# A change to a kernel

A Trainium2 kernel in raw Bass. Each change is traced through the code before it is run; then its result is given, and at the end why.

## The inputs

From the reference program:

~~~python
D_MODEL = 1024
BATCH = 1
SEQ = 512
DEPTH = 2
DEC_BATCH = 1
DEC_SEQ = 32
PAST_LEN = 256
CHUNK = 64
Q_BLOCK = 128
N_MEM = 256
MEM_HEADS = 4
MEM_HEAD = D_MODEL // MEM_HEADS
MEM_SCALE = MEM_HEAD ** -0.5
RG_WIDTH = D_MODEL // 4
RG_BLOCKS = 4
RG_BLOCK = RG_WIDTH // RG_BLOCKS
CONV_W = 4
LRU_C = 8.0
RW_HEADS = 4
RW_HEAD = 64
RW_WIDTH = RW_HEADS * RW_HEAD
RW_DECAY_LORA = 32
RW_A_LORA = 32
RW_G_LORA = 64
RW_IN = 3 * RW_WIDTH + RW_DECAY_LORA + RW_A_LORA + RW_G_LORA
RW_SPLITS = [RW_WIDTH, 2 * RW_WIDTH, 3 * RW_WIDTH, 3 * RW_WIDTH + RW_DECAY_LORA,
             3 * RW_WIDTH + RW_DECAY_LORA + RW_A_LORA]
GN_EPS = 64e-5
L2_EPS = 1e-12
MLA_HEADS = 8
QK_NOPE = 64
QK_ROPE = 32
V_HEAD = 64
Q_LORA = 256
KV_LORA = 128
MLA_IN = Q_LORA + KV_LORA + QK_ROPE
MLA_WIDTH = MLA_HEADS * V_HEAD
MLA_SCALE = (QK_NOPE + QK_ROPE) ** -0.5
ROPE_BASE = 10000.0
MIX_IN = 2 * RG_WIDTH + RW_IN + MLA_IN
MIX_SPLITS = [RG_WIDTH, 2 * RG_WIDTH, 2 * RG_WIDTH + RW_IN]
EPS = 1e-6
~~~

The reference program's inputs, by name, type and shape:

~~~text
x_prompt: float32 [1, 512, 1024]
x_sample: float32 [1, 32, 1024]
state_rg_conv: float32 [2, 1, 3, 256]
state_rg_h: float32 [2, 1, 256]
state_rw_shift: float32 [2, 1, 896]
state_rw_wkv: float32 [2, 1, 4, 64, 64]
cache_mla_ckv: float32 [2, 1, 256, 128]
cache_mla_krope: float32 [2, 1, 256, 32]
cache_mem_k: float32 [2, 1, 256, 4, 256]
cache_mem_v: float32 [2, 1, 256, 4, 256]
mem_prompt: float32 [1, 256, 1024]
norm_mix: float32 [2, 1024]
w_in: float32 [2, 1024, 1824]
rg_conv_w: float32 [2, 4, 256]
rg_conv_b: float32 [2, 256]
rg_wa: float32 [2, 4, 64, 64]
rg_ba: float32 [2, 256]
rg_wx: float32 [2, 4, 64, 64]
rg_bx: float32 [2, 256]
rg_lambda: float32 [2, 256]
rw_mu: float32 [2, 896]
rw_w0: float32 [2, 256]
rw_w2: float32 [2, 32, 256]
rw_a0: float32 [2, 256]
rw_a2: float32 [2, 32, 256]
rw_g2: float32 [2, 64, 256]
rw_k_k: float32 [2, 256]
rw_k_a: float32 [2, 256]
rw_r_k: float32 [2, 4, 64]
rw_gn_w: float32 [2, 256]
rw_gn_b: float32 [2, 256]
mla_q_norm: float32 [2, 256]
mla_kv_norm: float32 [2, 128]
mla_w_uq: float32 [2, 256, 8, 96]
mla_w_uk: float32 [2, 128, 8, 64]
mla_w_uv: float32 [2, 128, 8, 64]
w_out: float32 [2, 1024, 1024]
norm_mem: float32 [2, 1024]
norm_mem_kv: float32 [2, 1024]
mem_w_q: float32 [2, 1024, 4, 256]
mem_w_k: float32 [2, 1024, 4, 256]
mem_w_v: float32 [2, 1024, 4, 256]
mem_w_o: float32 [2, 4, 256, 1024]
norm_ffn: float32 [2, 1024]
ffn_w1: float32 [2, 1024, 4096]
ffn_w2: float32 [2, 4096, 1024]
norm_final: float32 [1024]
~~~

## The kernel

This version passes the check below. Parts that the changes do not touch are left out, as marked.

~~~python
import numpy as np
import concourse.bass as bass
from concourse import mybir
from contextlib import ExitStack
DEPTH, SEQ, DEC, PAST, D = 2, 512, 32, 256, 1024
T = SEQ + DEC
HALF_T = T // 2
KT = D // 128
MEM, MHEADS = 256, 4
RG_COLS, CONV = 2, 4
RGW = (CONV - 1) + SEQ + (CONV - 1) + DEC
XCW = RGW - (CONV - 1)
# ... lines 13 to 16 left out
GRP = 128
# ... lines 18 to 20 left out
HEADS, NOPE, ROPE = 8, 64, 32
# ... lines 22 to 24 left out
KEYS = T + PAST
# ... lines 26 to 73 left out
UNIT_LIST = DENSE + FFN
NU = len(UNIT_LIST)
UNIT = {u: i for i, u in enumerate(UNIT_LIST)}
def _loads():
    loads = []
    for st, i in UNIT_LIST:
# ... lines 80 to 89 left out
def _placed():
    half, freed, parity, owner, at_, normal = [], [], [], [-1] * HALVES, 0, 0
    for n in range(DEPTH * NU):
        wide = UNIT_LIST[n % NU][0] != "f1"
# ... lines 94 to 103 left out
HALF, FREED, PARITY = _placed()
BEFORE = [max((m for m in range(n) if PARITY[m] == PARITY[n]), default=None) for n in range(DEPTH * NU)]
FIRST_UNITS = [0, 1] + [l * NU + UNIT[("out", i)] for l in range(DEPTH) for i in range(2)]
SPLITS_AT = {}
for _u in range(DEPTH * NU):
    if _u not in FIRST_UNITS:
        SPLITS_AT.setdefault(FREED[_u] + 1, []).append(_u)
EVAC_ENGINE = {st: "act" if st in ("mk", "mv") else "dve" for st, _ in UNIT_LIST}
EVACUATED = [t for t in UNIT_LIST if t[0] != "f1" and (t[0] != "mv" or t[1] % 2)]
EVAC_PER_LAYER = {e: sum(EVAC_ENGINE[t[0]] == e for t in EVACUATED) for e in ("act", "dve")}
def evac_value(layer, unit):
    eng = EVAC_ENGINE[UNIT_LIST[unit][0]]
    return eng, layer * EVAC_PER_LAYER[eng] + sum(
        EVAC_ENGINE[t[0]] == eng and t in EVACUATED for t in UNIT_LIST[:unit + 1])
# ... lines 118 to 121 left out
NORM_PARTS = [(0, 2 * GRP), (2 * GRP, T)]
NORM_UNITS = (34, 35, 36)
OUT_ROWS = (0, 1, 4, 5, 6, 7, 2, 3)
# ... lines 125 to 157 left out
def _rec_steps():
# ... lines 159 to 168 left out
    lanes[1], first = lanes[1][alone:], lanes[1][:alone]
    slots = [("factor", 0, i) for i in range(FACTOR_STEPS)] + first
# ... lines 171 to 188 left out
PER_LAYER = {
    "sq_ready": 24, "sq_added": 21, "rms_sum": 3, "rms_rstd": 3, "h_hi": 32, "h_ready": 32,
# ... lines 191 to 203 left out
    "gn_sum": 4, "gn_mean": 2, "gn_sq": 2, "gn_var": 1, "gn_ln": 1, "gn_rstd": 2, "g_out": 2, "gn_gated": 2, "rw_y": 2,
# ... lines 205 to 208 left out
    "a_score": 40, "a_max": 40, "a_exp": 40, "a_norm": 40, "a_T": 40, "a_T_out": 40, "a_pv": 20, "a_o": 20,
# ... lines 210 to 212 left out
def build(nc, wall, lw_d, vec_d, cst_d, x_d, mem_d, mks_d, mvs_d, outs):
# ... lines 214 to 218 left out
    with ctx:
# ... lines 220 to 236 left out
        xT, hT, ring, lw, vec, derv, cst, rs, stat, last_rows, mrs = carve(
            0, ARENA, xT=(8, T), hT=(8, T), ring=(RING, 8, 128), lw=(NLW,), vec=(DEPTH, NV), derv=(DEPTH, 12),
            cst=(NCST,), rs=(T,), stat=(64,), last_rows=(30,), mrs=(MEM,))
        FIX = col["end"]
        hL = place("hL", col["hT"], [128, 8, T], F32R)
        hH = place("hH", FIX, [128, 8, T], F32R)
# ... lines 243 to 245 left out
        xs, kk, cq, ckv, kr, rg, gate, raw, ell, bneg, aq, ak, aP, aPT = carve(
            MIX, ARENA, xs=(RWT, FR), kk=(2, FR), cq=(2, T), ckv=(T,), kr=(T,), rg=(2, RGW), gate=(2, T),
# ... lines 248 to 252 left out
        aqL = place("aqL", col["hT"], [128, 2, T], F32R)
# ... lines 254 to 258 left out
        k_others, = carve(col["rg"] + 792, col["gate"] + 64, k_others=(KEYS - SEQ,))
# ... lines 260 to 270 left out
        S, = carve(col["end"], MIX, S=(3, 2, CH))
        ctx1 = carve(col["ell"], col["aq"], **{n + "1": v for n, v in one.items()})
        rstd_early, = carve(col["end"], col["aq"], rstd_early=(2, 2 * GRP))
        ctx1 += carve(col["rg"], col["gate"] + 64, TK1=(3, 256), decay=(NCH, 2))
# ... lines 275 to 277 left out
        yrw = hT[:, 2:4, :]
# ... lines 279 to 297 left out
        hid, hidL, hidH = (hT, hid_odd), (hL, hidL_odd), (hH, hidH_odd)
        PS = ctx.enter_context(nc.psum_tensor("PS", [128, 8 * 512], F32))
        def C(name, a, b, rows=slice(0, 128)):
            return cst[rows, CST[name] + a:CST[name] + b]
        def V(l, name, i=0):
            return vec[:, l, VEC[name] + i:VEC[name] + i + 1]
        def W(name, a, b, rows=slice(0, 128)):
            return lw[rows, LW[name] + a:LW[name] + b]
# ... lines 306 to 317 left out
        def Q(q, n=T):
            return PS[:, q * 1024 + 512 - (n + 1) // 2:q * 1024 + 512 - (n + 1) // 2 + n]
# ... lines 320 to 328 left out
        pe_done = sem("pe_done")
        w_hi, w_lo = sem("w_hi"), sem("w_lo")
        evac = {"act": sem("evac_act"), "dve": sem("evac_dve")}
# ... lines 332 to 339 left out
        before = dict(sq_ready=8, sq_added=7, rms_sum=1, rms_rstd=1)
        def at(l, name, i=1):
            return before.get(name, 0) + l * PER_LAYER[name] + i
        def tile_no(l, st, i=0):
            return l * NU + UNIT[(st, i)]
        def load_no(l, st, i):
            return l * NT + LOAD[(st, i)]
        def raw_slot(n):
            l, (st, i) = n // NU, UNIT_LIST[n % NU]
# ... lines 349 to 353 left out
        def wait_raw_read(e, m):
            l, (st, i) = m // NT, LOADS[m % NT]
            if st != "f1":
                e.wait_ge(w_lo, tile_no(l, st, i) + 1)
            elif i % 2:
                e.wait_ge(w_lo, tile_no(l, st, 7 * (i // 2) + M4) + 1)
            else:
                e.wait_ge(w_lo, tile_no(l, st, 7 * (i // 2) + M2) + 1)
                e.wait_ge(s["comb"], at(l, "comb", 4 * (i // 2 - PLAIN) + 4))
        def up_source(l, q, j):
            first, second = load_no(l, "f1", 2 * q), load_no(l, "f1", 2 * q + 1)
            return {M1: raw_half(first, 0), M5: sums[:, 0, :], M6: sums[:, 1, :], M2: raw_half(first, 1),
                    M7: raw_half(second, 0), M4: raw_half(second, 1), M3: sums[:, 1, :]}[j]
        def weights_of(n, k):
            return [p[:, HALF[n] + k // 4, 128 * (k % 4):128 * (k % 4) + 128] for p in (wH, wL)]
        def up_banks(l, q):
            a, b = (2 * PARITY[tile_no(l, "fp", i)] for i in (2 * PLAIN - 2, 2 * PLAIN - 1))
# ... lines 371 to 379 left out
        def wait_tile(e, l, st, i):
            e.wait_ge(pe_done, tile_no(l, st, i) + 1)
        def wait_evac(e, l, st, i):
            eng, v = evac_value(l, UNIT[(st, i)])
            e.wait_ge(evac[eng], v)
# ... lines 385 to 405 left out
        def wait_bank(e, l, use):
# ... lines 407 to 414 left out
            elif kind == "w":
                e.wait_ge(s["a_o"], at(l, "a_o", weighed_no(n)))
            elif kind == "g":
                name = ("gn_mean", "gn_var", "gn_gated")[n]
# ... lines 419 to 421 left out
            else:
                e.wait_ge(s["k_out"], at(l, "k_out", 2 * (n // 4) + n % 4 - 1))
                e.wait_ge(s["k_kept"], at(l, "k_kept", n // 4 + n % 4 - 1))
        def weave(recurrence, attention):
            for turn in TURNS:
                next(recurrence if turn == "r" else attention, None)
            for program in (recurrence, attention):
                for _ in program:
                    pass
        def weighed(n):
            return bank(5, 0, n)
        def crossed(x, a=0, b=256):
            return bank(7, 256 * x + a, 256 * x + b)
        def two_banks(x, a, b, rows=slice(0, 128)):
            return PS[rows, 1024 * x:1024 * x + 1024].rearrange("p (h n) -> p h n", h=2)[:, :, a:b]
        def slot_of_out(l, i):
            return load_no(l, "out", i) % RING
        def cqH(l, k):
            return ringR[:, slot_of_out(l, k), 0:T]
        def uqH(l, h):
            return pair(ringR[:, slot_of_out(l, h % 2), T:T + 256])
        def uq(w, h):
            return w[:, LW["uq"]:LW["uq"] + 2 * HEADS * 128].rearrange("p (k h n) -> p k h n", k=2, h=HEADS)[:, :, h, :]
        def akL(l, j):
            return akL1[:, :] if j else ringR[:, slot_of_out(l, 2), 0:KEYS]
# ... lines 447 to 453 stand in the diff
        def nth(kind, g, b=0):
            mine = [step for step in REC_STEPS if step[0] == kind]
            return mine.index((kind, g, b)) + 1
        def live(g):
            return slice(0, 64 * len(chunks_of(g)))
        def far(g):
            return slice(0, 128) if len(chunks_of(g)) == 2 else rows_of[1]
        def frames(g, c):
            return slice(GRP * g + CH * c, GRP * g + CH * c + CH)
        def mem_bank(n):
            return 7 if n < 13 else n - 9
        def in_turn(*programs):
            left = list(programs)
            while left:
                left = [p for p in left if next(p, "end") != "end"]
        def values_bank(l, i):
            return 6 if i // 2 % 2 else 2 * PARITY[tile_no(l, "mv")]
        block = ctx.enter_context(nc.Block())
        @block.sync
        def _(e):
            def load(n):
                if n >= RING:
                    wait_raw_read(e, n - RING)
                l, (st, i) = n // NT, LOADS[n % NT]
                if st == "out" and i < 2:
                    e.wait_ge(s["q_mm"], at(l, "q_mm", 2 * HEADS))
# ... lines 480 to 491 left out
            for k in range(8):
                e.wait_ge(y_ready, k + 1)
                e.dma_start(outs["y_out"][:, k, :], hT[:, k, :]).then_inc(stored["y"], 16)
            e.wait_ge(stored["y"], 16 * 8)
        @block.gpsimd
        def _(e):
            def put(kind, out, src):
                e.dma_start(out, src).then_inc(stored[kind], 16)
            def add_squares(r, first=1, last=7):
                for k in range(first, last + 1):
# ... lines 502 to 509 left out
            def combine(l, q, i):
                first, second = load_no(l, "f1", 2 * q), load_no(l, "f1", 2 * q + 1)
                done = lambda p, j: e.wait_ge(w_lo, tile_no(l, "f1", 7 * p + j) + 1)
# ... lines 513 to 518 left out
                elif i == 1:
                    e.wait_ge(s["comb"], at(l, "comb", 4 * (q - PLAIN) + 1))
                    wait_load(e, first)
                    if q > PLAIN:
                        done(q - 1, M3)
                    e.tensor_tensor(sums[:, 1, :], sums[:, 0, :], raw_half(first, 0), ALU.subtract)\
                        .then_inc(s["comb"], 1)
                elif i == 2:
                    e.tensor_tensor(raw_half(second, 0), raw_half(first, 0), raw_half(second, 0), ALU.subtract)\
                        .then_inc(s["comb"], 1)
                else:
                    done(q, M6)
                    e.tensor_tensor(sums[:, 1, :], raw_half(first, 1), sums[:, 1, :], ALU.subtract)\
                        .then_inc(s["comb"], 1)
            load_small(0)
            for l in range(DEPTH):
                if l:
                    e.wait_ge(pe_done, l * NU)
# ... lines 537 to 597 left out
        def _(e):
            def mm(out, a, b, start=True, stop=True):
                return e.matmul(out, lhsT=a, rhs=b, start=start, stop=stop)
            def halves(out, a, b, start=True, stop=True, n=T):
# ... lines 602 to 604 left out
            def rms(r):
                e.wait_ge(s["sq_added"], 7 * (r + 1))
                halves(Q(2), ones, sq[:, 0, :]).then_inc(s["rms_sum"], 1)
            def three(product, out, a, b, first, last):
                product(out, a[0], b[0], first, False)
                product(out, a[0], b[1], False, False)
                return product(out, a[1], b[0], False, last)
            def beside_in(l, i):
                if i == 0:
                    rms(3 * l)
                elif i in (2, 3):
# ... lines 616 to 622 left out
                    rows = slice(32 * m, 32 * m + 32)
                    for t in range(2):
                        halves(Q(2 + t), W("low", 128 * t, 128 * t + 128, rows), xs[rows, 6, 0:T])\
                            .then_inc(s["low_z"], 1)
                elif i in (4, 5):
# ... lines 628 to 632 left out
                    for t in range(2):
                        halves(Q(2 + t, XCW), W(("wa", "wx")[i - 4], 128 * t, 128 * t + 128), xc[:, t, :],
                               n=XCW).then_inc(s["rg_z"], 1)
                elif i == 6:
                    e.wait_ge(s["kk_sq"], at(l, "kk_sq"))
                    e.wait_ge(s["rg_gates"], at(l, "rg_gates"))
                    for t in range(2):
                        halves(Q(2 + t), bones, e1[:, t, :]).then_inc(s["kk_sum"], 1)
                elif i == 12:
                    e.wait_ge(s["kk_rstd"], at(l, "kk_rstd"))
                    e.wait_ge(s["lat_sq"], at(l, "lat_sq"))
                    for t in range(2):
                        halves(Q(2), ones, lat_sq[:, t, :], t == 0, t == 1)
                    halves(Q(3), ones, lat_sq[:, 2, :]).then_inc(s["lat_sum"], 1)
                elif i == 13:
                    e.wait_ge(s["rk_ready"], at(l, "rk_ready"))
                    e.wait_ge(s["lat_rstd"], at(l, "lat_rstd"))
                    for t in range(2):
                        halves(Q(2 + t), bones, e2[:, t, :]).then_inc(s["rk_sum"], 1)
            def dense(*args, **kw):
                for _ in dense_steps(*args, **kw):
                    pass
            def mem_product(l, i, k):
                n = tile_no(l, "mo", i)
                if k == 0:
                    e.wait_ge(w_lo, n + 1)
                    eng, v = evac_value(BEFORE[n] // NU, BEFORE[n] % NU)
                    e.wait_ge(evac[eng], v)
                e.wait_ge(s["h_ready"], at(l, "h_ready", 24 + k + 1))
                last = three(halves, Q(PARITY[n]), weights_of(n, k),
                             [p[:, k, :] for p in (hH, hL)], k == 0, k == 7)
                if k == 7:
                    last.then_inc(pe_done, 1)
            def dense_steps(l, st, one=None, h_from=0, first=0):
                for i in range(first, {"in": N_IN}.get(st, 8)) if one is None else (one,):
                    n = tile_no(l, st, i)
                    e.wait_ge(w_lo, n + 1)
                    if BEFORE[n] is not None:
                        eng, v = evac_value(BEFORE[n] // NU, BEFORE[n] % NU)
# ... lines 672 to 680 stand in the diff
                        for m in range(2):
                            for k in range(4 * (i % 2), 4 * (i % 2) + 4):
                                last = three(mm, bank(values_bank(l, i) + m, 0, 256),
                                             [p[:, k, 128 * m:128 * m + 128] for p in (memH, memL)],
                                             [p[:, k % 4, :] for p in w], k == 0, k == 7)
                        last.then_inc(pe_done, 1)
                        continue
                    for j in range(8):
                        k = OUT_ROWS[j] if st == "out" else j
                        w = weights_of(n, k)
                        if st == "mk":
                            last = three(mm, bank(2 * PARITY[n], 0, MEM), w, [p[:, k, :] for p in (memH, memL)],
                                         k == 0, k == 7)
                        elif st == "f2":
                            last = three(halves, out, w, [p[i // 8 % 2][:, k, :] for p in (hidH, hidL)],
                                         k == 0, k == 7)
                        else:
                            if i == 0 and st != "mo":
                                e.wait_ge(s["h_ready"], at(l, "h_ready", h_from + j + 1))
                            last = three(halves, out, w, [p[:, k, :] for p in (hH, hL)], j == 0, j == 7)
                        if j == 7:
                            last.then_inc(pe_done, 1)
# ... lines 703 to 713 stand in the diff
                e.wait_ge(w_lo, n + 1)
                sevens = q - PLAIN
                if j == M1:
                    if q < 4:
                        wait_evac(e, l, "fp", q)
                    elif q > 4:
                        e.wait_ge(s["f_c21"], at(l, "f_c21", sevens))
                elif j == M5:
                    if q > 4:
                        e.wait_ge(s["f_c12"], at(l, "f_c12", sevens))
                elif j == M2:
                    if q == PLAIN:
                        wait_evac(e, l, "fp", 2 * PLAIN - 1)
                    elif q > 3:
                        e.wait_ge(s["f_c11"], at(l, "f_c11", sevens))
                elif j == M6:
                    e.wait_ge(s["f_a1"], at(l, "f_a1", sevens + 1))
                elif j == M7:
                    e.wait_ge(s["f_u2"], at(l, "f_u2", sevens + 1))
                elif j == M4:
                    e.wait_ge(s["f_u3"], at(l, "f_u3", sevens + 1))
                else:
                    e.wait_ge(s["f_c22"], at(l, "f_c22", sevens + 1))
                out = up_bank(l, q, {M5: 1, M3: 1, M2: 2}.get(j, 0))
                opens = j in (M1, M5, M2)
                if q == PLAIN and j in (M5, M6, M7, M4):
# ... lines 740 to 746 left out
                last.then_inc(pe_done, 1)
            def up_plain(l, i):
                n = tile_no(l, "fp", i)
                e.wait_ge(w_lo, n + 1)
                eng, v = evac_value(BEFORE[n] // NU, BEFORE[n] % NU)
                e.wait_ge(evac[eng], v)
                out = Q(PARITY[n])
                for k in range(8):
# ... lines 755 to 758 left out
                    w, x = weights_of(n, k), up_rows(k)
# ... lines 760 to 763 left out
                last.then_inc(pe_done, 1)
            e.wait_ge(cst_ld, 16)
            for l in range(DEPTH):
                dense(l, "in", h_from=0)
# ... lines 768 to 923 left out
                def norm_sum(i):
                    a, b = NORM_PARTS[i]
# ... lines 926 to 938 left out
                def norm_gate(i):
                    a, b = NORM_PARTS[i]
# ... lines 941 to 948 left out
                def project(n):
# ... lines 950 to 953 left out
                    if p < 2:
                        e.wait_ge(s["uq_lo"], at(l, "uq_lo", h + 1))
                        for k in range(2):
                            last = three(mm, o[:, 0:b - a], [uqH(l, h)[:, k, :], uq(lwL, h)[:, k, :]],
# ... lines 958 to 965 left out
                def score(u):
# ... lines 967 to 974 left out
                    if b < 4:
                        o, q, keys, rows = bank(bank_of(("s", u)), 0, 128 * b + 128), slice(128 * b, 128 * b + 128), \
                            slice(0, 128 * b + 128), slice(0, MKD)
                    else:
                        o, q, keys, rows = bank(bank_of(("s", u)), 0, KEYS - SEQ)[0:DEC, :], slice(SEQ, T), \
                            slice(SEQ, KEYS), slice(0, QKD)
                    mm(o, aqH[rows, j, q], akH[rows, j, keys], True, False)
# ... lines 982 to 1027 left out
                            weigh(u - 2)
                        yield
                        if h + 1 < HEADS and b < (2 if h % 2 == 0 else 4):
                            project(4 * (h + 1) + b)
                        if u in NORM_UNITS:
                            norm_early(NORM_UNITS.index(u))
                        if u:
                            turn(u - 1)
                        yield
                    turn(len(UNITS) - 1)
                    weigh(len(UNITS) - 2)
                    yield
                    weigh(len(UNITS) - 1)
                e.wait_ge(lw_rest, 16 * (l + 1))
                e.wait_ge(s["ckv_n"], at(l, "ckv_n"))
                e.wait_ge(s["bonus"], at(l, "bonus", 2))
                for kind, n in USES[:FIRST - 2]:
                    if kind == "p":
                        project(n)
                        continue
                    src = ckv[:, 128 * n:128 * n + (128 if n < 4 else DEC)] if n < 5 else \
                        W("ckv", 128 * (n - 5), 128 * (n - 4))
                    wait_bank(e, l, ("v", n))
                    mm(bank(bank_of(("v", n)))[0:src.shape[-1], :], src, W("uv", 0, 512)).then_inc(s["v_mm"], 1)
                wait_evac(e, l, "in", N_IN - 1)
                weave(recurrence(), attention())
# ... lines 1054 to 1060 stand in the diff
                def attention_mem():
                    for kind, n in MEM_STEPS:
                        if kind == "score":
                            u, (h, b) = n, MUNITS[n]
                            if u == 0:
                                wait_evac(e, l, "mv", 7)
                                e.wait_ge(mem_ld, 32 * (l + 1))
                            if b == 0:
                                wait_evac(e, l, "mq", 2 * h + 1)
                            if u >= 2:
                                e.wait_ge(s["m_exp"], at(l, "m_exp", u - 1))
                            m = 128 if b < 4 else DEC
                            keys = mkp if b < 4 else mks
                            for j in range(2):
                                last = mm(bank(4 + u % 2, 0, MEM)[0:m, :], mq[:, 2 * h + j, 128 * b:128 * b + m],
                                          keys[:, 2 * h + j, :], j == 0, j == 1)
                            last.then_inc(s["m_score"], 1)
                        elif kind == "turn":
                            u, m = n, 128 if MUNITS[n][1] < 4 else DEC
                            e.wait_ge(s["m_norm"], at(l, "m_norm", u + 1))
                            if u:
                                e.wait_ge(s["m_T_out"], at(l, "m_T_out", u))
                            for j in range(2):
                                last = e.transpose(bank(6, 128 * j, 128 * j + m),
                                                   mP[0:m, u % 2, 128 * j:128 * j + 128], ident[0:m, 0:m])
                            last.then_inc(s["m_T"], 1)
# ... lines 1087 to 1099 left out
                def mem_dense():
                    yield from dense_steps(l, "mq", h_from=16)
# ... lines 1102 to 1109 left out
                dense(l, "mo", first=2)
                for st, i in FFN:
# ... lines 1112 to 1115 left out
                    else:
                        dense(l, "f2", i)
            rms(3 * DEPTH)
        @block.scalar
        def _(e):
# ... lines 1121 to 1128 left out
            def split(n):
                l, (st, i) = n // NU, UNIT_LIST[n % NU]
                if st == "f1":
                    q, j = i // 7, i % 7
                    if j in (M5, M6, M7, M3):
                        e.wait_ge(s["comb"], at(l, "comb", 4 * (q - PLAIN) + (M5, M6, M7, M3).index(j) + 1))
                    else:
                        wait_load(e, load_no(l, "f1", 2 * q + (j == M4)))
                else:
                    wait_load(e, load_no(l, st, i))
                if FREED[n] >= 0:
                    e.wait_ge(pe_done, FREED[n] + 1)
                if st == "f1":
                    act(wH[:, HALF[n], :], up_source(l, q, j), ACT.Copy).then_inc(w_hi, 1)
                else:
                    act(wH[:, HALF[n]:HALF[n] + 2, :].rearrange("p a b -> p (a b)"),
                        ring[:, load_no(l, st, i) % RING].rearrange("p a b -> p (a b)"), ACT.Copy).then_inc(w_hi, 1)
            def ahead(l, st, i):
                for n in SPLITS_AT.get(tile_no(l, st, i), ()):
                    split(n)
# ... lines 1149 to 1154 left out
            def rstd(r):
                e.wait_ge(s["rms_sum"], r + 1)
                link(act(rs, Q(2), ACT.Ln, scale=1.0 / D, bias=K(C_EPS)))
                act(rs, rs, ACT.Exp, scale=-0.5).then_inc(s["rms_rstd"], 1)
            def scaled_hi(l, gain, k):
                act(hH[:, k, :], xT[:, k, :], ACT.Copy, scale=V(l, gain, k)).then_inc(s["h_hi"], 1)
            def mixed_hi(src, k):
                act(hH[:, k, :], src[:, k, :], ACT.Copy).then_inc(s["h_hi"], 1)
            e.wait_ge(vec_ld, 16)
            for k in range(8):
                e.wait_ge(x_ld[k // 2], 16)
                if k in (1, 7):
                    split(k // 7)
# ... lines 1168 to 1171 left out
            for l in range(DEPTH):
# ... lines 1173 to 1179 left out
                for i in range(N_IN):
# ... lines 1181 to 1189 left out
                    elif i in (3, 4):
                        if l == 0 and i == 3:
                            e.wait_ge(setup_vec, 1)
                        for t in range(2 * i - 6, 2 * i - 4):
                            e.wait_ge(s["low_z"], at(l, "low_z", t + 1))
                            act((ell if t < 2 else bneg)[:, t % 2, 0:T], Q(2 + t % 2), ACT.Tanh, scale=0.5,
                                bias=derv[:, l, 4 + t:5 + t]).then_inc(s["low_gate"], 1)
                    elif i == 5:
                        for t in range(2):
                            e.wait_ge(s["rg_z"], at(l, "rg_z", t + 1))
                            act(ra[:, t, :], Q(2 + t, XCW), ACT.Tanh, scale=0.5, bias=derv[:, l, t:t + 1])\
                                .then_inc(s["rg_a"], 1)
                    elif i == 6:
                        e.wait_ge(s["kk_raw"], at(l, "kk_raw"))
                        act(e1, kk[:, :, 0:T], ACT.Square).then_inc(s["kk_sq"], 1)
                        for t in range(2):
                            e.wait_ge(s["rg_z"], at(l, "rg_z", t + 3))
                            last = act(rix[:, t, :], Q(2 + t, XCW), ACT.Tanh, scale=0.5, bias=derv[:, l, 2 + t:3 + t])
# ... lines 1208 to 1216 left out
                    elif i == 7:
                        for t in range(2):
                            e.wait_ge(s["kk_sum"], at(l, "kk_sum", t + 1))
                            last = act(e1[:, t, :], Q(2 + t), ACT.Ln, bias=K(C_L2))
# ... lines 1221 to 1235 left out
                    elif i == 13:
                        e.wait_ge(s["lat_sum"], at(l, "lat_sum"))
                        act(lat_r[:, 0, :], Q(2), ACT.Ln, scale=1.0 / 256, bias=K(C_EPS))
                        link(act(lat_r[:, 1, :], Q(3), ACT.Ln, scale=1.0 / 128, bias=K(C_EPS)))
# ... lines 1240 to 1256 left out
                def merged_out(g, b):
                    x, r = lane_of(g), live(g)
                    e.wait_ge(s["merge"], at(l, "merge", nth("merge", g, b)))
                    if b < levels_of(g) - 1:
                        act(XX[x].rearrange("p a b n -> p a (b n)"), two_banks(x, 0, 256), ACT.Copy)\
# ... lines 1262 to 1273 left out
                def recurrence():
                    for kind, g, b in REC_STEPS:
                        if kind == "factor" and b == 2:
                            decays()
                        elif kind == "tokens":
                            tokens_out(g)
                        elif kind == "merge":
                            merged_out(g, b)
                        elif kind == "solve":
                            solved_out(g)
                        yield
                def norm_early(i):
                    if i == 1:
                        e.wait_ge(s["gn_mean"], at(l, "gn_mean", 1))
                        act(rstd_early, yrw[:, :, slice(*NORM_PARTS[0])], ACT.Square).then_inc(s["gn_sq"], 1)
                    elif i == 2:
                        e.wait_ge(s["gn_var"], at(l, "gn_var"))
                        link(act(rstd_early, rstd_early, ACT.Ln, scale=1.0 / 64, bias=K(C_GN)))
                        act(rstd_early, rstd_early, ACT.Exp, scale=-0.5).then_inc(s["gn_rstd"], 1)
                def sums_kept():
                    e.wait_ge(s["gn_sum"], at(l, "gn_sum", 2))
                    act(rstd_early, norm_sums(l, 0), ACT.Copy).then_inc(s["gn_var"], 1)
                def group_norm():
                    e.wait_ge(s["y_out"], at(l, "y_out", NCH))
                    split(tile_no(l, "out", 0))
                    mixed_hi(rgo, OUT_ROWS[0])
# ... lines 1300 to 1313 stand in the diff
                def queries_hi(n):
                    h, p = n // 4, n % 4
                    e.wait_ge(s["q_sum"], at(l, "q_sum", 2 * h + p + 1))
                    a, b = PIECES[p]
                    act(aqH[0:QKD, h % 2, a:b], hT[0:QKD, h % 2, a:b], ACT.Copy).then_inc(s["q_hi"], 1)
                def keys_hi(n):
                    h, p = n // 4, n % 4
                    if h >= 2:
                        e.wait_ge(s["a_score"], at(l, "a_score", 5 * (h - 1)))
                    a, b = PIECES[p]
                    if h % 2:
                        e.wait_ge(s["k_kept"], at(l, "k_kept", h - 1 + p - 1))
                        act(akH[0:64, 1, a:b], keys_kept(h - 1, p), ACT.Copy).then_inc(s["k_hi"], 1)
                        return
                    e.wait_ge(s["k_mm"], at(l, "k_mm", h + p - 1))
                    o = bank(bank_of(("p", n)), 0, b - a)
                    act(akH[0:64, 0, a:b], o[0:64, :], ACT.Copy).then_inc(s["k_hi"], 1)
                    if h:
                        e.wait_ge(s["k_out"], at(l, "k_out", 2 * h))
                    act(keys_kept(h, p), o[64:128, :], ACT.Copy).then_inc(s["k_kept"], 1)
                def turned_out(u):
                    h, b = UNITS[u]
                    e.wait_ge(s["a_T"], at(l, "a_T", u + 1))
                    if b < 4:
                        last = act(turned(u), bank(6, 0, 128 * b + 128), ACT.Copy)
                    else:
# ... lines 1340 to 1342 left out
                def head_out(u):
# ... lines 1344 to 1346 left out
                    act(hT[:, 4 + h // 2, 128 * b:128 * b + n], weighed(n), ACT.Copy).then_inc(s["a_o"], 1)
# ... lines 1348 to 1371 left out
                            uq_hi(h + 2)
                        if u == NORM_UNITS[1]:
                            sums_kept()
                        yield
                    turned_out(len(UNITS) - 1)
                    head_out(len(UNITS) - 2)
                    yield
                    head_out(len(UNITS) - 1)
                e.wait_ge(s["rows_kept"], at(l, "rows_kept", 2))
                for kind, j in USES[:FIRST - 2]:
                    if kind == "p":
                        keys_hi(j)
                        continue
                    if j == 5:
                        e.wait_ge(s["rg_done"], at(l, "rg_done"))
                    n = DEC if j == 4 else 128
                    e.wait_ge(s["v_mm"], at(l, "v_mm", j + 1))
                    act(values(j)[0:n, :], bank(bank_of(("v", j)))[0:n, :], ACT.Copy).then_inc(s["v_out"], 1)
                e.wait_ge(s["frames_zeroed"], at(l, "frames_zeroed"))
                weave(recurrence(), attention())
                group_norm()
                for i in range(8):
                    ahead(l, "out", i)
                    if l == 0 and i == 0:
                        e.wait_ge(tokens_ld, 16)
                        for k in range(8):
# ... lines 1398 to 1404 stand in the diff
                    if i == 5:
                        e.wait_ge(s["mem_scaled"], at(l, "mem_scaled"))
                        act(memH[:, :, :], mem32, ACT.Copy).then_inc(s["mem_hi"], 1)
                    wait_evac(e, l, "out", i)
                    square(3 * l + 1, i)
                for st in ("mk", "mv"):
                    for i in range(8):
                        ahead(l, st, i)
                        if st == "mk":
                            if i == 0:
                                wait_tile(e, l, "out", 7)
                            scaled_hi(l, "g_mem", i)
                        if (st, i) == ("mv", 3):
                            rstd(3 * l + 1)
                        if st == "mv" and i % 2 == 0:
                            continue
                        wait_tile(e, l, st, i)
                        if st == "mk":
                            act(mkp[:, i, :], bank(2 * PARITY[tile_no(l, st, i)], 0, 256),
                                ACT.Copy).then_inc(evac["act"], 1)
                        else:
                            o = values_bank(l, i) * 512
                            act(mvp[:, :, 128 * i - 128:128 * i + 128], pair(PS[:, o:o + 1024])[:, :, 0:256],
                                ACT.Copy).then_inc(evac["act"], 1)
                def queries_mem():
                    for i in range(8):
# ... lines 1431 to 1435 left out
                    for i in range(FILL_STEPS):
                        if i in ROUND_AT:
                            k = ROUND_AT[i]
                            e.wait_ge(s["m_o"], at(l, "m_o", 2 * k + 2))
                            mixed_hi(oT, k)
# ... lines 1441 to 1462 left out
                mixed_hi(oT, 7)
# ... lines 1464 to 1527 left out
        def _(e):
# ... lines 1529 to 1535 left out
            def split(n):
                e.wait_ge(w_hi, n + 1)
                l, (st, i) = n // NU, UNIT_LIST[n % NU]
                if st == "f1":
                    tt(wL[:, HALF[n], :], up_source(l, i // 7, i % 7), plain(wH[:, HALF[n], :]),
                       ALU.subtract).then_inc(w_lo, 1)
                    return
                whole = [m[:, HALF[n]:HALF[n] + 2, :].rearrange("p a b -> p (a b)") for m in (wH, wL)]
                tt(whole[1], ring[:, load_no(l, st, i) % RING].rearrange("p a b -> p (a b)"), plain(whole[0]),
                   ALU.subtract).then_inc(w_lo, 1)
            def ahead(l, st, i):
                for n in SPLITS_AT.get(tile_no(l, st, i), ()):
                    split(n)
            def scaled_lo(l, h_from, gain, k):
                e.wait_ge(s["h_hi"], at(l, "h_hi", h_from + k + 1))
                stt(hL[:, k, :], xT[:, k, :], V(l, gain, k), plain(hH[:, k, :]), ALU.mult, ALU.subtract)\
                    .then_inc(s["h_ready"], 1)
            def mixed_lo(l, h_from, src, k, j):
                e.wait_ge(s["h_hi"], at(l, "h_hi", h_from + j + 1))
                tt(hL[:, k, :], src[:, k, :], plain(hH[:, k, :]), ALU.subtract).then_inc(s["h_ready"], 1)
            def take_tile(l, st, i):
                wait_tile(e, l, st, i)
                return Q(PARITY[tile_no(l, st, i)])
            def residual(l, st, i):
# ... lines 1560 to 1563 left out
                tt(xT[:, k, :], ps, xT[:, k, :], ALU.add).then_inc(evac["dve"], 1)
# ... lines 1565 to 1567 left out
            for k in range(8):
                if k in (1, 7):
                    split(k // 7)
# ... lines 1571 to 1589 left out
            for l in range(DEPTH):
# ... lines 1591 to 1599 left out
                for i, name in enumerate(IN):
# ... lines 1601 to 1612 left out
                    if name[0] == "x":
                        tt(raw[:, t, 1:1 + SEQ], ps[:, 0:SEQ], rs[:, 0:SEQ], ALU.mult)
                        tt(raw[:, t, 2 + SEQ:RWW], ps[:, SEQ:T], rs[:, SEQ:T], ALU.mult).then_inc(evac["dve"], 1)
# ... lines 1616 to 1629 left out
                    elif name[:2] == "cq":
                        tt(cq[:, t, :], ps, rs, ALU.mult).then_inc(evac["dve"], 1)
                    elif name == "ckv":
                        tt(ckv, ps, rs, ALU.mult).then_inc(evac["dve"], 1)
                    elif name == "kr":
                        tt(kr[rope, :], ps[rope, :], C("cos", 0, T, rope), ALU.mult)
                        tt(aq[rope, 0, :], ps[swap, :], C("sin", 0, T, swap), ALU.mult).then_inc(evac["dve"], 1)
# ... lines 1637 to 1639 left out
                    elif name[0:2] == "ga":
                        tt(gate[:, t, :], ps, rs, ALU.mult).then_inc(evac["dve"], 1)
                    else:
                        tt(rg[:, t, 3:3 + SEQ], ps[:, 0:SEQ], rs[:, 0:SEQ], ALU.mult)
                        tt(rg[:, t, 6 + SEQ:RGW], ps[:, SEQ:T], rs[:, SEQ:T], ALU.mult).then_inc(evac["dve"], 1)
# ... lines 1645 to 1676 left out
                    elif i == 9:
# ... lines 1678 to 1684 left out
                        link(tt(gx, gate, gate, ALU.mult))
                    elif i == 10:
                        link(ts(gx, gx, 0.044715, 1.0, ALU.mult, ALU.add))
                        tt(gx, gx, gate, ALU.mult).then_inc(s["rg_gelu_in"], 1)
                    elif i == 11:
                        e.wait_ge(s["rg_gelu"], at(l, "rg_gelu"))
                        link(stt(gate, gx, 1.0, gate, ALU.add, ALU.mult))
                        e.wait_ge(s["rows_kept"], at(l, "rows_kept", 1))
                        stt(rgo, gate, 0.5, rh, ALU.mult, ALU.mult).then_inc(s["rg_done"], 1)
# ... lines 1694 to 1703 left out
                    elif i == 13:
                        e.wait_ge(s["rows_kept"], at(l, "rows_kept", 2))
                        for t in range(2):
                            e.wait_ge(s["rk_sum"], at(l, "rk_sum", t + 1))
                            tt(bonus[:, t, :], Q(2 + t), xs[:, 4 + t, 0:T], ALU.mult).then_inc(s["bonus"], 1)
# ... lines 1709 to 1730 left out
                def score_l_out(g):
                    x, r = lane_of(g), live(g)
                    e.wait_ge(s["score_l"], at(l, "score_l", nth("score_l", g)))
                    tt(pair(LG[x].rearrange("p a n -> p (a n)"))[r], two_banks(x, 0, 256, r),
                       bc(C("mask2", 0, 256, r), 2)[:, :, :], ALU.mult)
                    q = far(g)
                    tt(pair(P[x].rearrange("p a n -> p (a n)"))[q], two_banks(x, 256, 384, q),
                       bc(C("lev", 0, 128, q), 2), ALU.mult).then_inc(s["score_l_out"], 1)
                def score_m_out(g):
                    x, r = lane_of(g), live(g)
                    e.wait_ge(s["score_m"], at(l, "score_m", nth("score_m", g)))
                    tt(pair(MG[x].rearrange("p a n -> p (a n)"))[r], two_banks(x, 0, 256, r),
# ... lines 1743 to 1755 left out
                def blocks_out(g):
# ... lines 1757 to 1759 left out
                    tt(XX[x][:, 0, 0:2 * n, :].rearrange("p (c t) n -> p c (t n)", t=2), two_banks(x, 0, 128)[:, 0:n, :],
# ... lines 1761 to 1784 left out
                        elif kind == "blocks":
                            blocks_out(g)
                        elif kind == "state":
                            states_out(g, b)
                        yield
                def norm_mean(i):
                    y = yrw[:, :, slice(*NORM_PARTS[i])]
                    e.wait_ge(s["gn_sum"], at(l, "gn_sum", 2 * i + 1))
                    stt(y, norm_sums(l, i), -1.0 / 64, y, ALU.mult, ALU.add).then_inc(s["gn_mean"], 1)
                def norm_gated(i):
                    cols = slice(*NORM_PARTS[i])
                    e.wait_ge(s["gn_sq"], at(l, "gn_sq", i + 1))
                    e.wait_ge(s["g_out"], at(l, "g_out", i + 1))
                    for t in range(2):
                        gated = norm_sums(l, i, True)[:, t, :]
                        stt(yrw[:, t, cols], yrw[:, t, cols], V(l, "gn_w", t), gated, ALU.mult, ALU.mult)
                        ins = stt(bonus[:, t, cols], bonus[:, t, cols], V(l, "gn_b", t), gated, ALU.add, ALU.mult)
                    ins.then_inc(s["gn_gated"], 1)
                    e.wait_ge(s["gn_gated"], at(l, "gn_gated", i + 1))
                def norm_end(i):
                    y = yrw[:, :, slice(*NORM_PARTS[i])]
                    e.wait_ge(s["gn_rstd"], at(l, "gn_rstd", i + 1))
                    link(tt(y, y, norm_rstd(i), ALU.mult))
                    tt(y, y, bonus[:, :, slice(*NORM_PARTS[i])], ALU.add).then_inc(s["rw_y"], 1)
                def group_norm():
                    norm_mean(1)
# ... lines 1811 to 1822 stand in the diff
                    h, p = n // 4, n % 4
                    if h >= 2:
                        e.wait_ge(s["a_score"], at(l, "a_score", 5 * (h - 1)))
                    i = 2 * h + p + 1
                    e.wait_ge(s["q_mm"], at(l, "q_mm", i))
                    a, b = PIECES[p]
                    q, ps = hT[:, h % 2, a:b], bank(bank_of(("p", n)), 0, b - a)
                    tt(q[0:QKD, :], ps[0:QKD, :], C("cos", a, b, slice(0, QKD)), ALU.mult)
                    tt(rs[rope, a:b], ps[swap, :], C("sin", a, b, swap), ALU.mult).then_inc(s["q_read"], 1)
                    e.wait_ge(s["q_read"], at(l, "q_read", i))
                    tt(q[rope, :], q[rope, :], rs[rope, a:b], ALU.add).then_inc(s["q_sum"], 1)
                def queries_lo(n):
                    h, p = n // 4, n % 4
                    e.wait_ge(s["q_hi"], at(l, "q_hi", 2 * h + p + 1))
                    a, b = PIECES[p]
                    tt(aqL[0:QKD, h % 2, a:b], hT[0:QKD, h % 2, a:b], plain(aqH[0:QKD, h % 2, a:b]),
                       ALU.subtract).then_inc(s["q_out"], 1)
                def rotary_keys_lo(j):
                    tt(akL(l, j)[rope, 0:T], kr[rope, :], plain(akH[rope, j, 0:T]), ALU.subtract)
                    tt(akL(l, j)[rope, T:KEYS], W("kr", 0, PAST, rope), plain(akH[rope, j, T:KEYS]), ALU.subtract)
                def keys_lo(n):
                    h, p = n // 4, n % 4
                    e.wait_ge(s["k_hi"], at(l, "k_hi", 2 * h + p - 1))
                    a, b = PIECES[p]
                    if h % 2:
# ... lines 1848 to 1924 left out
                def queries_mem():
                    for i in range(8):
                        for k in range(8):
                            if k == 0:
                                ahead(l, "mq", i)
                            if k == 7:
                                ps = take_tile(l, "mq", i)
                                tt(mq[:, i, :], ps, rs, ALU.mult).then_inc(evac["dve"], 1)
# ... lines 1933 to 1982 left out
                for st, i in FFN:
                    ahead(l, st, i)
                    if st == "fp":
# ... lines 1986 to 1989 left out
                        stt(hid[0][:, i, :], take_tile(l, "fp", i), 0.0, rs, ALU.max, ALU.mult)\
                            .then_inc(evac["dve"], 1)
# ... lines 1992 to 2029 left out
            for k in range(8):
                stt(hT[:, k, :], xT[:, k, :], C("g_final", k, k + 1), rs, ALU.mult, ALU.mult).then_inc(y_ready, 1)
# ... lines 2032 to 2036 left out
def _constants(norm_final):
    f = np.float32
    c = np.zeros((128, NCST), f)
    def put(name, a, rows=slice(0, 128)):
        c[rows, CST[name]:CST[name] + a.shape[1]] = a
# ... lines 2042 to 2069 left out
def kernel(**inputs):
# ... lines 2071 to 2075 left out
    def rows(m):
# ... lines 2077 to 2084 left out
    def put(name, at, m, r=slice(0, 128)):
# ... lines 2086 to 2100 left out
    st = a["state_rw_wkv"][:, 0].transpose(0, 1, 3, 2)
# ... lines 2102 to 2106 left out
    place = {"x": rw0, "cq": mla0, "ckv": mla0 + 256, "g": 0, "gate": 256}
# ... lines 2108 to 2113 left out
    for t, (stg, i) in enumerate(LOADS):
        w, first, k = 128, 0, 0
        if stg == "in":
            at, w = order[i]
            m = rotary if at is None else w_in[:, :, at:at + w]
            first = NOPE if at is None else 0
# ... lines 2120 to 2126 left out
        wall[:, t, :, :, first:first + w] = m.reshape(L, 8, 128, w).transpose(0, 2, 1, 3)
    wall = wall.reshape(L, NT, 128, 1024)
    x = np.concatenate([a["x_prompt"][0], a["x_sample"][0]], 0)
    arrays = {
        "wall": wall, "lw_in": lw, "vec_in": vec, "cst_in": _constants(a["norm_final"]),
        "x_in": rows(np.ascontiguousarray(x.T)), "mem_in": rows(np.ascontiguousarray(a["mem_prompt"][0].T)),
# ... lines 2133 to 2144 left out
    last = o["last_out"]
# ... lines 2146 to 2159 left out
~~~

## The check

Each version is built for the chip and then run in the instruction-level simulator with its race detector on. The run must end, and the outputs must be finite and agree with the reference within bounds. A version can fail by a data race, a semaphore race, a deadlock, NaN or inf, wrong values, a read of memory that it has not written, or a refusal by the build. The simulator fills memory that was never written with NaN and refuses most reads of bytes that still belong to an earlier tile. The race detector takes semaphore waits and drains, with what follows from them, as order. Queue order serves between TensorE's matmuls and transposes, except in the row-tile case below; on another engine it does not order a compute instruction's write after an earlier compute instruction's read, whatever the distance. It also counts as data races, when nothing orders them, two engines on one PSUM bank and 32-partition quadrant, reads included; two matmuls from different row tiles of one tiling mode into one bank and quadrant; and two Pool instructions in which different Q7 cores both read or both write the same 16 partitions, the cores being counted from each operand's start partition. A wait on an engine's compute instruction covers its earlier compute instructions. Most reads of SBUF or PSUM bytes last written under another tensor's name are refused, padding included.

## Change 1, to the kernel above

~~~diff
--- before.py
+++ after.py
@@ -447,7 +447,8 @@
         def norm_sums(l, i, gate=False):
             if i == 0:
                 return pair(bank(5))
-            return two_banks((PARITY[tile_no(l, "out")] + (not gate)) % 2, 0, NORM_PARTS[1][1] - NORM_PARTS[1][0])
+            n = NORM_PARTS[1][1] - NORM_PARTS[1][0]
+            return two_banks(3 if gate else (PARITY[tile_no(l, "out")] + 1) % 2, 0, n)
         def norm_rstd(i):
             a, b = NORM_PARTS[i]
             return ell[:, :, a:b] if i else rstd_early
@@ -672,9 +673,6 @@
                         e.wait_ge(evac[eng], v)
                     if st == "f2" and i % 8 == 0:
                         e.wait_ge(s["hid_lo"], at(l, "hid_lo", i + 8))
-                    if st == "out" and i < 2:
-                        name = ("gn_gated", "gn_ln")[i]
-                        e.wait_ge(s[name], at(l, name, 2 - i))
                     out = Q(PARITY[n])
                     if st == "mv":
                         w = [p[:, HALF[n]:HALF[n] + 2, :].rearrange("p a (b n) -> p (a b) n", b=2) for p in (wH, wL)]
@@ -703,11 +701,29 @@
                         yield
                     if st == "in":
                         beside_in(l, i)
-                    if (st, i) == ("out", 1) and l == 0:
+                    if (st, i) == ("out", 2) and l == 0:
                         e.wait_ge(msq_added, 7)
                         mm(bank(6, 0, MEM), ones, msq[:, 0, :]).then_inc(mem_sum, 1)
                     if (st, i) == ("mk", 3):
                         rms(3 * l + 1)
+            def out_begun(l):
+                for rows in (range(6), range(6, 8)):
+                    for i in range(2):
+                        n = tile_no(l, "out", i)
+                        if rows[0] == 0:
+                            e.wait_ge(w_lo, n + 1)
+                            eng, v = evac_value(BEFORE[n] // NU, BEFORE[n] % NU)
+                            e.wait_ge(evac[eng], v)
+                            if i:
+                                e.wait_ge(s["gn_ln"], at(l, "gn_ln"))
+                        for j in rows:
+                            if i == 0:
+                                e.wait_ge(s["h_ready"], at(l, "h_ready", 8 + j + 1))
+                            k = OUT_ROWS[j]
+                            last = three(halves, Q(PARITY[n]), weights_of(n, k), [p[:, k, :] for p in (hH, hL)],
+                                         j == 0, j == 7)
+                        if rows[-1] == 7:
+                            last.then_inc(pe_done, 1)
             def up(l, i):
                 q, j = i // 7, i % 7
                 n = tile_no(l, "f1", i)
@@ -1054,7 +1070,8 @@
                 norm_sum(1)
                 norm_gate(1)
                 norm_squares(1)
-                dense(l, "out", h_from=8)
+                out_begun(l)
+                dense(l, "out", first=2)
                 e.wait_ge(s["memn"], at(l, "memn"))
                 dense(l, "mk")
                 dense(l, "mv")
@@ -1300,14 +1317,15 @@
                     e.wait_ge(s["gn_mean"], at(l, "gn_mean", 2))
                     act(norm_rstd(1), yrw[:, :, slice(*NORM_PARTS[1])], ACT.Square).then_inc(s["gn_sq"], 1)
                     mixed_hi(rgo, OUT_ROWS[1])
-                    mixed_hi(hT, OUT_ROWS[2])
+                    for k in OUT_ROWS[2:4]:
+                        mixed_hi(hT, k)
+                    split(tile_no(l, "out", 1))
+                    for k in OUT_ROWS[4:6]:
+                        mixed_hi(hT, k)
                     e.wait_ge(s["gn_sum"], at(l, "gn_sum", 4))
                     act(norm_rstd(1), norm_sums(l, 1), ACT.Ln, scale=1.0 / 64, bias=K(C_GN)).then_inc(s["gn_ln"], 1)
                     e.wait_ge(s["gn_ln"], at(l, "gn_ln"))
                     act(norm_rstd(1), norm_rstd(1), ACT.Exp, scale=-0.5).then_inc(s["gn_rstd"], 1)
-                    for k in OUT_ROWS[3:6]:
-                        mixed_hi(hT, k)
-                    split(tile_no(l, "out", 1))
                     e.wait_ge(s["rw_y"], at(l, "rw_y", 2))
                     for k in OUT_ROWS[6:]:
                         mixed_hi(hT, k)
@@ -1398,7 +1416,7 @@
                             if k > 1:
                                 e.wait_ge(msq_added, k - 1)
                             act(msq[:, min(k, 1), :], mem32[:, k, :], ACT.Square).then_inc(msq_ready, 1)
-                    if l == 0 and i == 2:
+                    if l == 0 and i == 3:
                         e.wait_ge(mem_sum, 1)
                         link(act(mrs, bank(6, 0, MEM), ACT.Ln, scale=1.0 / D, bias=K(C_EPS)))
                         act(mrs, mrs, ACT.Exp, scale=-0.5).then_inc(mem_rstd, 1)
@@ -1811,12 +1829,11 @@
                     e.wait_ge(stored["wkv"], 32 * (l + 1))
                     split(tile_no(l, "out", 0))
                     for j in range(8):
-                        if j == 2:
+                        if j == 4:
+                            split(tile_no(l, "out", 1))
+                        elif j == 6:
                             norm_gated(1)
-                        elif j == 4:
                             norm_end(1)
-                        elif j == 6:
-                            split(tile_no(l, "out", 1))
                         k = OUT_ROWS[j]
                         mixed_lo(l, 8, hT if k >= 2 else rgo, k, j)
                 def queries_out(n):
~~~

### Trace

1. The diff, hunk by hunk.
- `norm_sums`: the part-1 gate product moves from `two_banks(PARITY[out 0])` to `two_banks(3)`, banks 6 and 7, columns 0 to 288. The part-1 sums stay in the pair of the other parity.
- `dense_steps`: tiles out 0 and out 1 lose the waits `gn_gated` 2 and `gn_ln` 1.
- The `mem_sum` matmul into bank 6 moves from after out 1 to after out 2. New `out_begun` runs rows 0..5 of out 0 and out 1, then rows 6..7 of both.
- `dense(l, "out", h_from=8)` becomes `out_begun(l)` plus `dense(l, "out", first=2)`.
- ACT `group_norm`: rows 4, 5, `split(out 1)`, rows 6, 7, then Ln and Exp, then rows 2, 3.
- ACT: the wait on `mem_sum` moves from i == 2 to i == 3.
- DVE `group_norm`: `split(out 1)` at j == 4; `norm_gated(1)` and `norm_end(1)` at j == 6.

2. PSUM geometry. `Q(q)` with n = 544 starts at column 1024q + 240, so it takes 272 columns of bank 2q and 272 of bank 2q+1. `Q(0)` is banks 0 and 1; `Q(1)` is banks 2 and 3. `two_banks(3, 0, 288)` is PS columns 3072..3360 and 3584..3872, inside the 8 banks, 288 fp32 each, legal for a matmul output.

3. Does out 0 overwrite something without the `gn_gated` wait? Its pair no longer holds the gate. Older users are the recurrence lanes, `two_banks(x, ...)`, read by ACT and DVE. The first matmul of out 0 follows `e.wait_ge(s["h_ready"], at(l, "h_ready", 8 + j + 1))` with j = 0. That increment comes from DVE's first `mixed_lo`, after DVE's whole recurrence and attention work, and that instruction waits `h_hi` 9, which ACT raises in `group_norm` after its own `weave`. Both engines' earlier PSUM reads are covered.

4. Does out 1 overwrite the sums? Its pair is the other parity, holding sums read by DVE (`norm_mean`) and then by ACT's Ln. `if i: e.wait_ge(s["gn_ln"], at(l, "gn_ln"))` stands before its first matmul, as the removed wait did (2 - 1 = 1). The `gn_mean` read precedes the Square, the squares product and so the Ln. The parity table is left out; the old pair of waits shows the same assignment, gate under out 0 and sums under out 1.

5. Are two open accumulation groups safe? The Trainium skill's PSUM page says that a start matmul clears bits over its bank and quadrants. Out 0 and out 1 use different bank pairs, so the interruption after row j = 5 keeps each partial sum. The flags are `j == 0` and `j == 7`, once per group. The `pe_done` order is out 0, then out 1, as tile numbers require.

6. Progress, by hand, l = 0. ACT: `split(out 0)`, h_hi 9, gn_mean 2, Square, h_hi 10, 11, 12, `split(out 1)`, h_hi 13, 14, then gn_sum 4. DVE: lo 9..12, `split(out 1)` after w_hi, lo 13, 14. PE: `norm_sum(1)`, `norm_gate(1)`, `norm_squares(1)` are issued before `out_begun`, so gn_sum 4 depends on no out tile. PE runs out 0 rows 0..5 on h_ready 9..14, then out 1 on w_lo and gn_ln. DVE then does `norm_gated(1)` and `norm_end(1)` on gn_rstd 2; ACT gets rw_y 2, gives h_hi 15 and 16; DVE gives h_ready 15 and 16; PE finishes. No cycle in the printed waits.

7. Could ACT's earlier `split(out 1)` wait on a tile that has not run? Its `pe_done` wait is for `FREED[n] + 1`. In the old order it also came before `rw_y` and rows 6..7, without which out 0 could not end, so the freed tile precedes out 0. The w_hi and w_lo order stays out 0, out 1.

8. Rows 4..7 of hT. `hL` stands at `col["hT"]`, so `mixed_lo` replaces hT row k in place. ACT's read of row k comes before, by `h_hi`. Row 7 of hT is written by ACT's last `head_out`; before `mixed_hi` reads it there now stand `split(out 0)`, two rgo rows, the Square, rows 4 to 6 and `split(out 1)`. The self-wait on `gn_ln` no longer precedes this read. It is a read after write, not a write after a read, with several instructions of the same queue between, unlike the adjacent pairs that `link` guards.

9. Does writing hH rows 5..7 before gn_sum 4 overwrite a live operand? `gn_mean` 2 already implies that PE passed `norm_sum(1)`, after its whole weave. Only `norm_gate(1)` and `norm_squares(1)` remain; the latter reads ell, and hH is placed at FIX. The placement of other contexts is partly left out, so this rests on the printed names.

10. Who used banks 6 and 7 before `norm_gate(1)`? Bank 6 held attention transposes, read by ACT in `turned_out`; the last `weigh` consumes the turned copy, so that read must have ended before PE goes on. Bank 7 is `crossed`, recurrence. Its last reader and the body of `norm_gate` are left out; `norm_sum(1)` needs the complete yrw first. A DVE state read after the last y would be open here, but no printed line shows one in bank 7.

11. Next writers of banks 6 and 7. DVE reads the gate in `norm_gated(1)` before the j = 6 `mixed_lo`; PE waits h_ready 15 and 16 before completing out 0. The `mem_sum` matmul follows out 2, so the gate read is finished. The later mv tiles in bank 6 come after the `memn` wait.

12. DVE reorder. `norm_gated(1)` waits gn_sq 2 before changing yrw in place and ends with a self-wait on `gn_gated`; `norm_end(1)` waits gn_rstd 2. `mixed_lo` rows 2 and 3 follow h_hi 15 and 16, which follow rw_y 2. The data is the same.

13. `mem_sum`. PE out 2 needs evac of out 0; ACT at i == 3 has passed evac of out 2 and waits for a matmul queued right after out 2. ACT's use at i == 5, `mem_scaled`, comes later. If the consumer of `mem_rstd` sat on DVE ahead of the out 2 residual there would be a cycle, but that line is left out and no printed line says so.

14. Weighing. Each removed wait is replaced: gn_gated by the move to banks 6 and 7 plus h_ready, gn_ln by the wait kept for out 1. The riskiest access is the gate product in banks 6 and 7: its later overwrite is closed by h_ready 15, its start against bank 7 readers only partly visible. The `mem_rstd` consumer is the second unseen point. The forecast is a pass, with a PSUM race as the leading alternative.

Verdict before the run: it passes the check (chance of passing: 72 in 100).

### Result

The version failed with a data race.

~~~text
RaceCondition: Single-core race (core 0)
READ(hT_50) without proper synchronization with prior op WRITE(hT_50) which is Activation instruction #288, but this READ is only synchronized with Activation instructions through #287.
Prior Instruction I-17306 : ACT Activation wait:S[a_pv]>=20 out=[dt.float32@hT_50_set+4320:[[4352, 128], [1, 32]]] in=[dt.float32@PS_set+2560:[[4096, 128], [1, 32]], 0, 1, 0] func=ActivationFunctionType.Copy  update:S[a_o]++1
Current Instruction I-17321 : ACT Activation out=[dt.float32r@hH_61_set+3808:[[4352, 128], [1, 544]]] in=[dt.float32@hT_50_set+3808:[[4352, 128], [1, 544]], 0, 1, 0] func=ActivationFunctionType.Copy  update:S[h_hi]++1
~~~

## Trying a fix

Both instructions are ACT. The write at hT+4320, 7*544+512, is the last `head_out`: row 7, frames 512 to 543, after a_pv 20, raising a_o to its twentieth count. The current read at 3808 is all of row 7 in `mixed_hi`. Step 8 saw that the `gn_ln` self-wait no longer precedes it, but wrongly took intervening instructions as order. `for k in OUT_ROWS[4:6]`, placed before Ln, set this off: its k are 6 and 7. The other waits reach ACT only through #287. A repair must wait for that write's completion. Waiting on a_o just before rows 6 and 7 does so without moving them back behind gn_sum 4. Rows 4 and 5 are older; rows 2 and 3 still follow rw_y.

~~~diff
--- before.py
+++ after.py
@@ -1321,4 +1321,5 @@
                         mixed_hi(hT, k)
                     split(tile_no(l, "out", 1))
+                    e.wait_ge(s["a_o"], at(l, "a_o", 20))
                     for k in OUT_ROWS[4:6]:
                         mixed_hi(hT, k)
~~~

The count is 20 per layer, so layer 0 waits for 20 and layer 1 for 40, each reached by the last `head_out` already queued on ACT. Completion of that write is then ordered before row 7 is read, and no later a_o increment can pass this wait. No deadlock follows from it. What remains is a fault this one hid: a left-out bank 7 reader, or the unseen consumer of `mem_rstd` on DVE. A pass is more likely. Chance of passing: 80 in 100.

The patched version passed the check.

The run confirms that a wait on the last `head_out` removes the race and that no other fault shows in this check; the patched version was not run on a chip. It cures the fault and keeps rows 5 to 7 ahead of Ln. Row 6 also waits, though its own writes are older; the wait could have stood just before row 7.

## Why change 1 failed

The race detector takes waits and drains as order, not the ACT queue. Before the change, the `gn_ln` self-wait, issued after every `head_out`, preceded the reads of rows 5, 6 and 7.

Chip harm is unclear. The Trainium skill's VectorE page measures stale reads between consecutive instructions, removed by one intervening DVE op; its ScalarE case is an accumulator output used as `scale`. Here eight ACT operations intervene.

The trace in hindsight. Step 8 went wrong. It found the pair, then closed it with "It is a read after write, not a write after a read, with several instructions of the same queue between". It assumed that the check's sentence on a write after an earlier read exempts the reverse case, and that distance on a queue serves as order.

The printed code guards a read after a write on this engine with a wait: ACT waits on its own `gn_ln` between Ln and Exp. The step did not ask whether `e.wait_ge(s["gn_mean"], at(l, "gn_mean", 2))` or the split's `pe_done` wait leads back to the last `a_o`; by the message, no wait before the read does.

Step 14's "Each removed wait is replaced" holds for the two PE waits it names, but it weighs only removed waits: ACT's `gn_ln` self-wait stayed, and row 7's read moved in front of it. Its "The riskiest access is the gate product in banks 6 and 7" was therefore wrong. The points left open in steps 10 and 13, bank 7 and the `mem_rstd` consumer, produced no failure in the patched version under this check.

To carry over. When a change moves a read ahead of a wait on its own engine's semaphore, look for every earlier write on that engine to the bytes that are read which the wait also covered, and find or add another wait that covers the last of them; outside TensorE, instructions in between do not count as order for the race detector.
